# A change to a kernel

A Trainium2 kernel in raw Bass. Each change is traced through the code before it is run; then its result is given, and at the end why.

## The inputs

From the reference program:

~~~python
D_MODEL = 1024
BATCH = 1
SEQ = 256
DEPTH = 2
CHUNK = 64
SB_BLOCK = 128
EPS = 1e-6
GLA_HEADS = 4
GLA_HEAD_K = 64
GLA_HEAD_V = 128
GLA_DK = GLA_HEADS * GLA_HEAD_K
GLA_DV = GLA_HEADS * GLA_HEAD_V
GLA_GATE_RANK = 16
GLA_GATE_NORMALIZER = 16.0
SB_HEADS = 8
SB_HEAD_DIM = 64
SB_D = SB_HEADS * SB_HEAD_DIM
MIX_WIDTH = GLA_DV + SB_D
IN_WIDTH = 2 * GLA_DK + 2 * GLA_DV + GLA_GATE_RANK + 3 * SB_D
CONV_WIDTH = 31
D_FF = -(-8 * D_MODEL // (3 * 256)) * 256
N_EVEN = (DEPTH + 1) // 2
N_ODD = DEPTH // 2
DEPTH_2 = 1
GRID_W = 64
CTX_LEN = 256
MLA_HEADS = 4
MLA_Q_LORA = 256
MLA_KV_LORA = 128
MLA_NOPE = 128
MLA_ROPE = 64
MLA_V = 128
MLA_WIDTH = MLA_HEADS * MLA_V
ROPE_BASE = 10000.0
ATTN_BLOCK = 128
HG_HEADS = 4
HG_K = 128
HG_V = 64
HG_WIDTH = HG_HEADS * HG_V
HG_CHUNK = 64
FN_GROUPS = 4
FN_GROUP_DIM = 64
FN_WIDTH = FN_GROUPS * FN_GROUP_DIM
MIX_WIDTH_2 = MLA_WIDTH + HG_WIDTH + FN_WIDTH
FFN_HIDDEN = -(-8 * D_MODEL // (3 * 256)) * 256
O_CQ = 0
def setup_inputs(seed=0):
    out = dict(first_inputs(seed))
    for name, value in second_inputs(seed + 1).items():
        if name != "x":
            out[name + "_2"] = value
    return out
def setup_inputs(seed=0):
    import zlib
    import numpy as np
    out = dict(_drawn_inputs(seed))
    spreads = {}
    factors = {'hy_sb_q_norm': 4.834,
     'hy_sb_k_norm': 5.265,
     'cv_b_pw1': 5.537,
     'cv_b_dw': 2.832,
     'cv_ln_b': 5.964,
     'cv_b_pw2': 3.645,
     'ctx_2': 3.852,
     'b_mod_2': 2.721,
     'norm1_g_2': 8.0,
     'norm2_g_2': 16.706,
     'q_norm_g_2': 8.0,
     'kv_norm_g_2': 8.0,
     'hg_norm_g_2': 8.0}
    for name, (base, spread) in spreads.items():
        noise = np.random.default_rng([zlib.crc32(name.encode()), seed]).standard_normal(out[name].shape)
        drawn = base * np.exp(spread * noise) if base else spread * noise
        out[name] = __import__('jax').numpy.asarray(drawn.astype(out[name].dtype))
    for name, factor in factors.items():
        out[name] = (out[name] * factor).astype(out[name].dtype)
    return out
~~~

## The kernel

This version passes the check below. Parts that the changes do not touch are left out, as marked.

~~~python
from contextlib import ExitStack
import numpy as np
P = 128
D, T, KT = 1024, 256, 8
FT = 22
BLK = 16
UNIT = BLK * P
SLOTS, RAW_SLOTS = 3, 2
CHUNK = 64
TAPS = 31
EPS = 1e-6
N_IN1, N_OUT, N_PW1, N_IN2 = 12, 4, 8, 11
N_FFN = 33
MODB = 48
# ... lines 15 to 17 left out
U_FFN = [U_OUT1 + N_OUT, 0, 0]
U_PW1 = U_FFN[0] + N_FFN
U_PW2 = U_PW1 + N_PW1
# ... lines 21 to 34 left out
CST = {"ones": (0, 128), "blk": (128, 128), "ident": (256, 128)}
# ... lines 36 to 46 left out
def program(nc, A):
# ... lines 48 to 51 left out
    with ExitStack() as ctx:
        sems = {}
        def S(name):
            if name not in sems:
                sems[name] = ctx.enter_context(nc.semaphore(name))
            return sems[name]
        base = -(-nc.sbuf_base // 64) * 64
        def at(name, kib, cols, dt=F32, parts=P):
            return nc.alloc_sbuf_tensor_at(name, [parts, cols], dt, offset=base + int(kib * 1024))
        raw = at("raw", 0, RAW_SLOTS * UNIT)[:, :].rearrange("p (s n) -> p s n", s=RAW_SLOTS)
        w_hi = at("w_hi", 16, SLOTS * UNIT, F32R)[:, :].rearrange("p (s n) -> p s n", s=SLOTS)
        w_lo = at("w_lo", 40, SLOTS * UNIT, F32R)[:, :].rearrange("p (s n) -> p s n", s=SLOTS)
# ... lines 64 to 67 left out
        HN = at("HN", 112, KT * T)[:, :].rearrange("p (k t) -> p k t", k=KT)
# ... lines 69 to 78 left out
        cst2 = at("cst2", 190, N_CS2)[:, :]
# ... lines 80 to 82 left out
        def prm(name, i=0, n=1):
            return par[:, PAR[name][0] + i:PAR[name][0] + i + n]
        ones, blk, ident = (cst[:, CST[n][0]:CST[n][0] + 128] for n in ("ones", "blk", "ident"))
        def c2(name):
            return cst2[:, CS2[name][0]:CS2[name][0] + CS2[name][1]]
        PS = ctx.enter_context(nc.psum_tensor("PS", [P, 8, 512], F32))[:, :, :]
        def banks(a, b):
            return PS[:, a:b, :].rearrange("p b n -> p (b n)")
        PROJ = at("PROJ", 156, N_IN1 * 512)[:, :].rearrange("p (u n) -> p u n", u=N_IN1)
        QKN = at("QKN", 180, 4 * 512)[:, :]
# ... lines 93 to 115 stand in the diff
        CTX = at("CTX", 168, KT * T)[:, :].rearrange("p (k t) -> p k t", k=KT)
        MU = at("MU", 176, T)[:, :]
        ZF = at("ZF", 156, 4096)[:, :].rearrange("p (d s h t) -> p d s h t", d=2, s=2, h=4)
# ... lines 119 to 134 left out
        MXS = at("MXS", 130, 32)[:, :]
# ... lines 136 to 165 left out
        def split_hi(act, u, slot, rslot, n):
            act.wait_ge(S(f"raw_loaded{rslot}"), n * 16)
            if not (isinstance(u, int) and u < SLOTS):
                act.wait_ge(S("unit_done"), u - (SLOTS - 1))
            nc.scalar.activation(w_hi[:, slot, :], raw[:, rslot, :], ACT.Copy).then_inc(S("hi_done"), 1)
        def split_lo(dve, u, slot, rslot):
            dve.wait_ge(S("hi_done"), u + 1)
            dve.tensor_tensor(w_lo[:, slot, :], raw[:, rslot, :], w_hi[:, slot, :].bitcast(F32),
                              ALU.subtract).then_inc(S("lo_done"), 1)
        def hi(act, u):
            if u < UNITS:
                split_hi(act, u, u % SLOTS, u % RAW_SLOTS, u // RAW_SLOTS + 1)
        def lo(dve, u):
            if u < UNITS:
                split_lo(dve, u, u % SLOTS, u % RAW_SLOTS)
# ... lines 181 to 186 left out
        def feature_unit(slot, outs, src, wait_k=None):
            for nb in range(2):
                for k in range(KT):
                    if nb == 0 and wait_k is not None:
                        wait_k(k)
                    H, L = wblk(slot, nb * KT + k)
                    last = split_mm(outs[nb], H, L, a_hi[:, k, src, :], a_lo[:, k, src, :], k == 0, k == KT - 1)
            return last
        def token_unit(slot, outs):
            for s, t, out in outs:
                for k in range(KT):
                    wh, wl = (w[:, slot, k * 256:(k + 1) * 256] for w in (w_hi, w_lo))
                    xh, xl = (a[:, k, s, t * P:(t + 1) * P] for a in (a_hi, a_lo))
                    nc.tensor.matmul(out, xh, wh, start=k == 0, stop=False)
                    nc.tensor.matmul(out, xl, wh, start=False, stop=False)
                    last = nc.tensor.matmul(out, xh, wl, start=False, stop=k == KT - 1)
            return last
# ... lines 204 to 287 left out
        def out_units_pe(pe, u0, event, update):
            for j in range(N_OUT):
# ... lines 290 to 293 left out
                outs = [PS[:, 4 + j % 2, nb * T:(nb + 1) * T] for nb in range(2)]
# ... lines 295 to 297 left out
        def ffn_pe(pe, f, event):
            u0 = U_FFN[f]
# ... lines 300 to 303 left out
            def gate_up(u, slot, fb, j, first=False):
# ... lines 305 to 307 left out
                outs = [PS[:, 4 + fb, g * T:(g + 1) * T] for g in range(2)]
                feature_unit(slot, outs, 0, (lambda k: wait_act(pe, event, k)) if first else None)\
                    .then_inc(S("unit_done"), 1)
            def down(u, slot, j, par_):
                pe.wait_ge(S("lo_done"), u + 1)
                for kk in range(2):
                    pe.wait_ge(S("h_lo_done"), (j + f * PAIRS) * 2 + kk + 1)
                    for nb in range(KT):
                        H, L = wblk(slot, kk * KT + nb)
# ... lines 317 to 331 left out
        def ffn_act(act, f):
            u0 = U_FFN[f]
# ... lines 334 to 355 left out
        def ffn_dve(dve, f, gate=None):
            u0 = U_FFN[f]
# ... lines 358 to 382 left out
            dve.wait_ge(S("unit_done"), u0 + N_FFN)
            for j in range(4):
                if gate is None:
                    ks = slice(2 * j, 2 * j + 2)
                    dve.tensor_tensor(X[:, ks, :], X[:, ks, :], PS[:, j, :].rearrange("p (k t) -> p k t", k=2),
                                      ALU.add).then_inc(S("x_updated"), 1)
                else:
                    for e in range(2):
                        k = 2 * j + e
# ... lines 392 to 400 stand in the diff
        @block.sync
        def _(sp):
            sp.dma_start(X.rearrange("p k t -> p (k t)"), A["xT"]).then_inc(S("x_loaded"), 16)
            for u in range(RAW_SLOTS):
                sp.dma_start(raw[:, u, :], raw_ap(u)).then_inc(S(f"raw_loaded{u}"), 16)
            with sp.Fori(0, UNITS // RAW_SLOTS - 1) as i:
                for s in range(RAW_SLOTS):
                    sp.wait_ge(S("lo_done"), i * RAW_SLOTS + (s + 1))
                    sp.dma_start(raw[:, s, :], raw_ap(i * RAW_SLOTS + (RAW_SLOTS + s)))\
                        .then_inc(S(f"raw_loaded{s}"), 16)
            sp.wait_ge(S("norm_hn"), 64)
            sp.dma_start(A["out"], HN.rearrange("p k t -> p (k t)")).then_inc(S("out_stored"), 16)
            sp.wait_ge(S("out_stored"), 16)
        @block.tensor
        def _(pe):
            def mod_blocks(a, b):
                for m in range(a, b):
                    pe.wait_ge(S(f"mod_loaded{m % 2}"), 16 * (m // 2 + 1))
                    if m == 0:
                        pe.wait_ge(S("csl_done"), 1)
                    for k in range(KT):
                        i = nc.tensor.matmul(PS[:, 7, 2 * m:2 * m + 2], modraw[:, m % 2, k * P:(k + 1) * P],
# ... lines 423 to 429 stand in the diff
                pe.wait_ge(S("norm_hn"), k + 1)
# ... lines 431 to 470 stand in the diff
                    i = nc.tensor.matmul(
                        PS[half(h % 2), n % 2, ((n // 2) * 2 + h // 2) * P:((n // 2) * 2 + h // 2 + 1) * P],
                        KTOK[r, (n // 2) * T + h * 64:(n // 2) * T + h * 64 + 64],
# ... lines 474 to 479 stand in the diff
                    i = nc.tensor.matmul(PS[:, 2 + h % 2, (h // 2) * T + n * 64:(h // 2) * T + n * 64 + 64],
                                         ST[half(h % 2), n, h // 2, :],
# ... lines 482 to 535 stand in the diff
                if j >= 2:
                    pe.wait_ge(S("cu_done"), j - 1)
# ... lines 538 to 552 stand in the diff
            norm_pe(pe, 4)
            norm_pe(pe, 5)
            pe.wait_ge(S("x_updated"), 16)
            for j in range(5):
                u = U_IN2 + j
                pe.wait_ge(S("lo_done"), u + 1)
                if j >= 2:
                    pe.wait_ge(S("in2_read"), j - 1)
                if j == 0:
                    pe.wait_ge(S("act_lo"), ACT_LO["mix2"] + 4)
                b = 2 * (j % 2)
                feature_unit(u % SLOTS, [PS[:, b + nb, :].rearrange("p (s t) -> p s t", s=2) for nb in range(2)],
                             slice(0, 2)).then_inc(S("unit_done"), 1)
            pe.wait_ge(S("lo_done"), U_IN2 + 6)
# ... lines 567 to 726 left out
            nc.tensor.matmul(PS[:, 3, :], blk, SQO, start=True, stop=True).then_inc(S("hg_oss"), 1)
# ... lines 728 to 731 left out
        @block.scalar
        def _(act):
# ... lines 734 to 741 stand in the diff
            for u in range(3):
# ... lines 743 to 756 stand in the diff
                                         bias=prm("bgate", a))
            i.then_inc(S("gate_read"), 1)
            act.wait_ge(S("gate_read"), 1)
# ... lines 760 to 807 stand in the diff
                    act.wait_ge(S("sb_o"), 4)
                else:
                    act.wait_ge(S("sb_o_read"), 2 * (j - 1))
# ... lines 811 to 819 stand in the diff
                if j >= 2:
# ... lines 821 to 826 stand in the diff
            for j in range(2):
                act.wait_ge(S("ln_d"), j + 1)
                nc.scalar.activation(SQ[:, 4 * j:4 * j + 4, :], HN[:, 4 * j:4 * j + 4, :], ACT.Square)\
                    .then_inc(S("ln_sq"), 1)
            act.wait_ge(S("ln_ss"), 1)
            nc.scalar.activation(RS, PS[:, 6, T:2 * T], ACT.Ln, scale=1.0 / D, bias=prm_eps).then_inc(S("ln_a"), 1)
            act.wait_ge(S("ln_a"), 1)
            nc.scalar.activation(RS, RS, ACT.Exp, scale=-0.5).then_inc(S("ln_a"), 1)
# ... lines 835 to 897 left out
            scale = 192 ** -0.5
            def ml_exp(i):
# ... lines 900 to 904 left out
                nc.scalar.activation(PR[:, i % 2, :], PS[:, (1, 3)[i % 2], :], ACT.Exp, scale=scale,
                                     bias=MXS[:, i:i + 1], accum_out=MXS[:, 8 + i:9 + i]).then_inc(S("ml_exp"), 1)
# ... lines 907 to 957 left out
            nc.scalar.activation(RSO, PS[:, 3, :], ACT.Ln, scale=1.0 / 64, bias=prm_eps).then_inc(S("hg_r"), 1)
            act.wait_ge(S("hg_r"), 2)
            nc.scalar.activation(RSO, RSO, ACT.Exp, scale=-0.5).then_inc(S("hg_r"), 1)
# ... lines 961 to 964 left out
            for j in range(N_OUT):
                hi(act, U_OUT2 + j + 2)
            norm_act(act, 6, lambda k: MOD[:, 24 + k, 0:1], after=SILU)
            ffn_act(act, 2)
            norm_act(act, 7, split=False, before=LN_EXP)
        @block.vector
# ... lines 971 to 995 stand in the diff
                dve.tensor_scalar(LA[:, a * T:(a + 1) * T], PS[:, 3, a * T:(a + 1) * T], prm("bgate", a), 0.0,
                                  ALU.add, ALU.min).then_inc(S("gate_read"), 1)
            dve.wait_ge(S("gate_read"), 3)
# ... lines 999 to 1004 stand in the diff
            dve.tensor_tensor(KEND.rearrange("p (m c) -> p m c", c=CHUNK),
# ... lines 1006 to 1019 stand in the diff
                for a in range(2):
                    U = PS[:, n % 2, ((n // 2) * 2 + a) * P:((n // 2) * 2 + a + 1) * P]
                    if n == 0:
                        dve.tensor_copy(ST[:, 0, a, :], U).then_inc(S("state_done"), 1)
                    else:
# ... lines 1025 to 1038 stand in the diff
            rg = RSG.rearrange("p (a e t) -> p a e t", a=2, e=2)
# ... lines 1040 to 1068 stand in the diff
            def plain(j):
                ks = slice(2 * j, 2 * j + 2)
                dve.tensor_tensor(X[:, ks, :], X[:, ks, :], PS[:, 4 + j % 2, :].rearrange("p (k t) -> p k t", k=2),
                                  ALU.add).then_inc(S("x_updated"), 1)
            residual_units(U_OUT1, plain)
            norm_dve(dve, 1, lambda k: prm("ffnn0", k))
            ffn_dve(dve, 0)
# ... lines 1076 to 1099 stand in the diff
                dve.tensor_tensor(HN[:, ks, :], HN[:, ks, :], MU.unsqueeze(1).to_broadcast([P, 4, T]), ALU.subtract)\
                    .then_inc(S("ln_d"), 1)
            dve.wait_ge(S("ln_a"), 2)
            for k in range(KT):
                dve.scalar_tensor_tensor(HN[:, k, :], HN[:, k, :], prm("lng", k), RS, ALU.mult, ALU.mult)\
                    .then_inc(S("ln_n"), 1)
            for j in range(4):
                ks = slice(2 * j, 2 * j + 2)
                dve.wait_ge(S("cv_hi"), j + 1)
                dve.tensor_tensor(a_lo[:, ks, 0, :], SQ[:, ks, :], a_hi[:, ks, 0, :].bitcast(F32), ALU.subtract)\
                    .then_inc(S("act_lo"), 1)
# ... lines 1111 to 1298 left out
            for a in range(2):
                dve.scalar_tensor_tensor(OH[:, a * T:(a + 1) * T], OH[:, a * T:(a + 1) * T], prm("hgg", a),
                                         RSO[:, a * T:(a + 1) * T], ALU.mult, ALU.mult).then_inc(S("hg_f"), 1)
            dve.wait_ge(S("hg_f"), 5)
            dve.tensor_tensor(MIX[:, 4:6, :].rearrange("p k t -> p (k t)"), OH, ZG, ALU.mult).then_inc(S("hg_out"), 1)
            mix_split_dve(dve, 1)
            def gated(j):
                for e in range(2):
                    k = 2 * j + e
                    i = dve.scalar_tensor_tensor(X[:, k, :], PS[:, 4 + j % 2, e * T:(e + 1) * T], MOD[:, 16 + k, 0:1],
                                                 X[:, k, :], ALU.mult, ALU.add)
# ... lines 1310 to 1312 left out
            ffn_dve(dve, 2, lambda k: MOD[:, 40 + k, 0:1])
            norm_dve(dve, 7, lambda k: prm("fing", k), split=False)
        @block.gpsimd
# ... lines 1316 to 1328 stand in the diff
    return a.reshape(k // P, P, n // P, P).transpose(2, 0, 1, 3)
def _feature_units(blocks):
    b = np.stack(blocks)
    return b.reshape(-1, BLK, P, P).transpose(0, 2, 1, 3).reshape(-1, P, UNIT)
def _token_units(w):
    return w.reshape(KT, P, -1, 256).transpose(2, 1, 0, 3).reshape(-1, P, UNIT)
def _ffn_units(wg, wu, wd):
    g, u = _tiles(wg), _tiles(wu)
    d = wd.reshape(FT, P, KT, P).transpose(0, 2, 1, 3)
# ... lines 1338 to 1345 left out
def _constants():
    ones = np.ones((P, P), np.float32)
    blk = np.kron(np.eye(2, dtype=np.float32), np.ones((64, 64), np.float32))
    cst = np.concatenate([ones, blk, np.eye(P, dtype=np.float32)], 1)
    i = np.arange(P)
    after = (i[:, None] > i[None, :]).astype(np.float32)
    before = (i[:, None] < i[None, :]).astype(np.float32)
# ... lines 1353 to 1359 left out
    masks.append(np.eye(P, dtype=bool))
# ... lines 1361 to 1381 left out
def _lay_out(v):
# ... lines 1383 to 1394 left out
    cq, ckv, kr, hq, hff, hfb, hi, hg, fn = (w2[:, a:b] for a, b in zip(c[:-1], c[1:]))
# ... lines 1396 to 1426 left out
def kernel(**inputs):
# ... lines 1428 to 1432 left out
    A = {k: nc.dram_tensor(k, a.shape, mybir.dt.float32, kind="ExternalInput").ap() for k, a in arrays.items()}
    A["out"] = nc.dram_tensor("out", (P, KT * T), mybir.dt.float32, kind="ExternalOutput").ap()
# ... lines 1435 to 1438 left out
~~~

## The check

Each version is built for the chip and then run in the instruction-level simulator with its race detector on. The run must end, and the outputs must be finite and agree with the reference within bounds. A version can fail by a data race, a semaphore race, a deadlock, NaN or inf, wrong values, a read of memory that it has not written, or a refusal by the build. The simulator fills memory that was never written with NaN and refuses most reads of bytes that still belong to an earlier tile.

## Change 1, to the kernel above

~~~diff
--- before.py
+++ after.py
@@ -93,23 +93,26 @@
         csb = at("csb", 188, N_CSB)[:, :]
         tri, sbmask = csb[:, 0:128], csb[:, 128:512]
         GLR = at("GLR", 131, T, F32, 16)[:, :]
-        LA = at("LA", 73, 512)[:, :]
-        GE = at("GE", 75, 512)[:, :]
-        CUM = at("CUM", 77, 512)[:, :]
         RESET = at("RESET", 120, 512)[:, :]
-        KEND = at("KEND", 81, 512)[:, :]
-        KTOK = at("KTOK", 83, 512)[:, :]
-        DEC = at("DEC", 85, 8)[:, :]
-        ST = at("ST", 86, 1024)[:, :].rearrange("p (n a v) -> p n a v", n=4, a=2)
-        OG = at("OG", 90, 1024)[:, :]
-        OR = at("OR", 94, 1024)[:, :]
-        RSG = at("RSG", 98, 1024)[:, :]
+        LA = at("LA", 122, 512)[:, :]
+        GE = at("GE", 124, 512)[:, :]
+        CUM = at("CUM", 126, 512)[:, :]
+        KEND = at("KEND", 128, 512)[:, :]
+        KTOK = at("KTOK", 190, 512)[:, :]
+        DEC = at("DEC", 192, 8)[:, :]
+        ST = at("ST", 193, 1024)[:, :].rearrange("p (n a v) -> p n a v", n=4, a=2)
+        OG = at("OG", 198, 1024)[:, :]
+        OR = at("OR", 202, 1024)[:, :]
+        RSG = at("RSG", 152, 1024)[:, :]
         SQF = at("SQF", 104, 2048)[:, :]
         RSF = at("RSF", 112, 2048)[:, :]
-        SBL = at("SBL", 120, 768)[:, :].rearrange("p (e n) -> p e n", e=2)
-        SBK = at("SBK", 123, 768)[:, :].rearrange("p (e n) -> p e n", e=2)
-        SBM = at("SBM", 126, 768)[:, :].rearrange("p (e n) -> p e n", e=2)
-        SBZ = at("SBZ", 129, 768)[:, :].rearrange("p (e n) -> p e n", e=2)
+        SBZ = at("SBZ", 104, 3 * 768)[:, :].rearrange("p (g e n) -> p g e n", g=3, e=2)
+        SBL = at("SBL", 114, 2 * 768)[:, :].rearrange("p (g e n) -> p g e n", g=2, e=2)
+        SBK = at("SBK", 121, 768)[:, :].rearrange("p (e n) -> p e n", e=2)
+        SBM = at("SBM", 125, 2 * 768)[:, :].rearrange("p (g e n) -> p g e n", g=2, e=2)
+        PE_TILES = (5, 6, 7)
+        RING = 24
+        DG = at("DG", 120, RING * P)[:, :].rearrange("p (n m) -> p n m", n=RING)
         PADT = T + 32
         CU = at("CU", 156, KT * PADT)[:, :].rearrange("p (k t) -> p k t", k=KT)
         SIG = at("SIG", 166, 2 * T)[:, :].rearrange("p (f t) -> p f t", f=2)
@@ -392,9 +395,11 @@
                         i = dve.scalar_tensor_tensor(X[:, k, :], PS[:, j, e * T:(e + 1) * T], gate(k), X[:, k, :],
                                                      ALU.mult, ALU.add)
                     i.then_inc(S("x_updated"), 1)
-        tick = at("tick", 207.125, 8)[:, :]
         epsc = at("epsc", 207.1875, 2)[:, :]
         prm_eps = epsc[:, 0:1]
+        QK_BANK = (6, 6, 4, 5)
+        TAP_GAP = 12
+        MOD_EARLY = 28
         def half(e):
             return slice(64 * e, 64 * e + 64)
         block = ctx.enter_context(nc.Block())
@@ -423,7 +428,7 @@
                                              CSL[:, k, :], start=k == 0, stop=k == KT - 1)
                     i.then_inc(S("mod_done"), 1)
             pe.wait_ge(S("cst_loaded"), 16)
-            pe.wait_ge(S("memset_done"), 4)
+            pe.wait_ge(S("memset_done"), 3)
             norm_pe(pe, 0)
             pe.wait_ge(S("par_loaded"), 16)
             for k in range(KT):
@@ -431,40 +436,46 @@
                 i = nc.tensor.matmul(PS[0:16, 3, 0:T], par[:, PAR["wglr"][0] + 16 * k:PAR["wglr"][0] + 16 * k + 16],
                                      HN[:, k, :], start=k == 0, stop=k == KT - 1)
             i.then_inc(S("glr_mm"), 1)
-            with pe.Fori(0, 2) as i:
-                for q in range(6):
-                    pe.wait_ge(S("lo_done"), i * 6 + (q + 1))
-                    pe.wait_ge(S(f"bank{4 + q % 2}_free"), i * 3 + (q // 2 + 1))
-                    if q == 0:
-                        pe.wait_ge(S("act_lo"), 4)
-                    b = 4 + q % 2
-                    outs = [PS[:, b, t * T:(t + 1) * T] for t in range(2)]
-                    if q < 2:
-                        last = token_unit(q % SLOTS, [(0, t, outs[t]) for t in range(2)])
-                    else:
-                        last = feature_unit(q % SLOTS, outs, 0)
-                    last.then_inc(S("unit_done"), 1)
+            def in1(u):
+                pe.wait_ge(S("lo_done"), u + 1)
+                if u == 0:
+                    pe.wait_ge(S("act_lo"), 4)
+                if u >= 2:
+                    pe.wait_ge(S(f"proj{u % 2}_copied"), u // 2)
+                outs = [PS[:, 4 + u % 2, t * T:(t + 1) * T] for t in range(2)]
+                if u in (0, 1, 6, 7):
+                    last = token_unit(u % SLOTS, [(0, t, outs[t]) for t in range(2)])
+                else:
+                    last = feature_unit(u % SLOTS, outs, 0)
+                last.then_inc(S("unit_done"), 1)
+            def qk_ss(j):
+                pe.wait_ge(S("qk_sq"), j + 1)
+                if j == 0:
+                    pe.wait_ge(S("norm_rs"), 1)
+                if j == 1:
+                    pe.wait_ge(S("qk_rs"), 1)
+                if j >= 2:
+                    pe.wait_ge(S(f"proj{j % 2}_copied"), 6)
+                nc.tensor.matmul(PS[:, QK_BANK[j], :], blk, SQF[:, j * 512:(j + 1) * 512], start=True, stop=True)\
+                    .then_inc(S("qk_ss"), 1)
+            for u in range(6):
+                in1(u)
             pe.wait_ge(S("glr_done"), 1)
             for a in range(2):
                 i = nc.tensor.matmul(PS[:, 3, a * T:(a + 1) * T],
                                      par[0:16, PAR["wgate2"][0] + a * P:PAR["wgate2"][0] + (a + 1) * P],
                                      GLR, start=True, stop=True)
             i.then_inc(S("gate_mm"), 1)
-            for j in range(4):
-                pe.wait_ge(S("qk_sq"), j + 1)
-                if j == 3:
-                    pe.wait_ge(S("gate_read"), 3)
-                i = nc.tensor.matmul(PS[:, j, :], blk, SQF[:, j * 512:(j + 1) * 512], start=True, stop=True)
-                i.then_inc(S("qk_ss"), 1)
-            mod_blocks(0, 8)
+            in1(6)
+            in1(7)
             pe.wait_ge(S("kend_done"), 1)
             for t in range(2):
                 for a in range(2):
-                    i = nc.tensor.transpose(PS[:, 4, (t * 2 + a) * P:(t * 2 + a + 1) * P],
+                    i = nc.tensor.transpose(PS[:, 2, (t * 2 + a) * P:(t * 2 + a + 1) * P],
                                             KEND[:, a * T + t * P:a * T + (t + 1) * P], ident)
             i.then_inc(S("ktok_mm"), 1)
+            in1(8)
             pe.wait_ge(S("ktok_done"), 1)
-            pe.wait_ge(S("qk_rs"), 1)
             for n in range(4):
                 for h in range(4):
                     r = half(n % 2)
@@ -474,6 +485,8 @@
                         PROJ[r, h // 2, (n // 2) * T + (h % 2) * P:(n // 2) * T + (h % 2 + 1) * P],
                         start=True, stop=True)
             i.then_inc(S("upd_mm"), 1)
+            in1(9)
+            pe.wait_ge(S("gate_read"), 3)
             for n in range(4):
                 pe.wait_ge(S("state_done"), 2 * n + 2)
                 for h in range(4):
@@ -482,54 +495,71 @@
                                          PROJ[half(h % 2), 3, (h // 2) * T + n * 64:(h // 2) * T + n * 64 + 64],
                                          start=True, stop=True)
             i.then_inc(S("og_mm"), 1)
+            qk_ss(0)
+            in1(10)
             pe.wait_ge(S("og_sq"), 1)
             for e in range(2):
                 i = nc.tensor.matmul(PS[:, e, :], ones, OR[:, e * 512:(e + 1) * 512], start=True, stop=True)
             i.then_inc(S("og_ss"), 1)
+            qk_ss(1)
+            in1(11)
+            qk_ss(2)
+            qk_ss(3)
             def sb_z(g):
                 if g == 0:
-                    pe.wait_ge(S("qkn_done"), 2)
-                    pe.wait_ge(S("og_rs"), 2)
+                    pe.wait_ge(S("qkn_done"), 3)
+                    pe.wait_ge(S("og_rs"), 1)
+                if g == 1:
+                    pe.wait_ge(S("og_done"), 1)
+                if g == 2:
+                    pe.wait_ge(S("qkn_done"), 4)
                 if g >= 2:
-                    pe.wait_ge(S("sb_lz2"), g - 1)
+                    pe.wait_ge(S("sb_v"), 3 * g - 3)
                 for e in range(2):
                     r, b = half(e), 2 * (g % 2) + e
                     kT, qT = QKN[r, g * T:(g + 1) * T], QKN[r, 1024 + g * T:1024 + (g + 1) * T]
                     nc.tensor.matmul(PS[:, b, 0:256], kT[:, 0:P], qT, start=True, stop=True)
                     i = nc.tensor.matmul(PS[:, b, 256:384], kT[:, P:T], qT[:, P:T], start=True, stop=True)
                 i.then_inc(S("sb_z"), 1)
-            sb_z(0)
-            for g in range(4):
-                if g < 3:
-                    sb_z(g + 1)
+            def sb_between(g):
                 pe.wait_ge(S("sb_keep"), g + 1)
                 if g == 0:
-                    pe.wait_ge(S("bank5_free"), 7)
-                    pe.wait_ge(S("ktok_done"), 1)
+                    pe.wait_ge(S("qk_rs"), 7)
                 else:
                     pe.wait_ge(S("sb_lz2"), g)
                 for e in range(2):
-                    nc.tensor.matmul(PS[:, 4 + e, 0:384], tri, SBM[:, e, :], start=True, stop=False)
-                    i = nc.tensor.matmul(PS[:, 4 + e, 128:256], ones, SBM[:, e, 256:384], start=False, stop=True)
+                    nc.tensor.matmul(PS[:, 4 + e, 0:384], tri, SBM[:, g % 2, e, :], start=True, stop=False)
+                    i = nc.tensor.matmul(PS[:, 4 + e, 128:256], ones, SBM[:, g % 2, e, 256:384],
+                                         start=False, stop=True)
                 i.then_inc(S("sb_between"), 1)
+            def sb_out(g):
                 pe.wait_ge(S("sb_w"), g + 1)
                 if g:
                     pe.wait_ge(S("sb_o_read"), g)
-                else:
-                    pe.wait_ge(S("norm_rs"), 1)
                 for e in range(2):
                     hcol = (g * 2 + e) * 64
                     v = [PROJ[:, 6 + hcol // 256, t * T + hcol % 256:t * T + hcol % 256 + 64] for t in range(2)]
-                    nc.tensor.matmul(PS[half(e), 6, 0:256], v[0], SBZ[:, e, 0:256], start=True, stop=False)
-                    i = nc.tensor.matmul(PS[half(e), 6, 128:256], v[1], SBZ[:, e, 256:384], start=False, stop=True)
+                    nc.tensor.matmul(PS[half(e), 6, 0:256], v[0], SBZ[:, g % 3, e, 0:256], start=True, stop=False)
+                    i = nc.tensor.matmul(PS[half(e), 6, 128:256], v[1], SBZ[:, g % 3, e, 256:384],
+                                         start=False, stop=True)
                 i.then_inc(S("sb_o"), 1)
+            sb_z(0)
+            sb_z(1)
+            for g in range(6):
+                if g < 4:
+                    sb_between(g)
+                mod_blocks(4 * g, 4 * g + 4)
+                if g < 2:
+                    sb_z(g + 2)
+                if 1 <= g < 5:
+                    sb_out(g - 1)
             pe.wait_ge(S("sb_lz2"), 4)
             out_units_pe(pe, U_OUT1, "o1", 0)
             norm_pe(pe, 1)
-            mod_blocks(8, 12)
+            mod_blocks(24, 26)
             ffn_pe(pe, 0, "ffn0")
             norm_pe(pe, 2)
-            mod_blocks(12, 16)
+            mod_blocks(26, MOD_EARLY)
             for j in range(N_PW1):
                 u = U_PW1 + j
                 pe.wait_ge(S("lo_done"), u + 1)
@@ -538,15 +568,26 @@
                 outs = [PS[:, 4 + j % 2, g * T:(g + 1) * T] for g in range(2)]
                 feature_unit(u % SLOTS, outs, 0, (lambda k: wait_act(pe, "mix1", k)) if j == 0 else None)\
                     .then_inc(S("unit_done"), 1)
-                mod_blocks(16 + 4 * j, 20 + 4 * j)
+            for i_, k in enumerate(PE_TILES):
+                pe.wait_ge(S("cu_done"), k + 1)
+                for j in range(TAPS):
+                    n = i_ * TAPS + j
+                    pe.wait_ge(S("diag_built"), n + 1)
+                    nc.tensor.matmul(PS[:, i_, 0:T], DG[:, n % RING, :], CU[:, k, j:j + T], start=j == 0,
+                                     stop=j == TAPS - 1).then_inc(S("diag_used"), 1)
             for k in range(KT):
-                pe.wait_ge(S("cv_done"), k + 1)
+                if k in PE_TILES:
+                    pe.wait_ge(S("cv_pe_done"), PE_TILES.index(k) + 1)
+                elif k in (0, 2):
+                    pe.wait_ge(S("tap_done"), (2 if k == 0 else 5) * TAPS)
                 i = nc.tensor.matmul(PS[:, 6, 0:T], ones, HN[:, k, :], start=k == 0, stop=k == KT - 1)
             i.then_inc(S("ln_sum"), 1)
+            mod_blocks(MOD_EARLY, MOD_EARLY + 4)
             for k in range(KT):
                 pe.wait_ge(S("ln_sq"), k // 4 + 1)
                 i = nc.tensor.matmul(PS[:, 6, T:2 * T], ones, SQ[:, k, :], start=k == 0, stop=k == KT - 1)
             i.then_inc(S("ln_ss"), 1)
+            mod_blocks(MOD_EARLY + 4, MODB)
             out_units_pe(pe, U_PW2, "cv", 2)
             norm_pe(pe, 3)
             ffn_pe(pe, 1, "ffn1")
@@ -734,8 +775,7 @@
             act.dma_start(par, A["par"]).then_inc(S("par_loaded"), 16)
             act.dma_start(cst, A["cst"]).then_inc(S("cst_loaded"), 16)
             act.dma_start(csb, A["csb"]).then_inc(S("csb_loaded"), 16)
-            act.dma_start(cst2, A["cst2"]).then_inc(S("cst2_loaded"), 16)
-            act.wait_ge(S("memset_done"), 4)
+            act.wait_ge(S("memset_done"), 3)
             act.wait_ge(S("par_loaded"), 16)
             nc.scalar.activation(CSL.rearrange("p k c -> p (k c)"), prm("c2", 0, 16), ACT.Silu).then_inc(S("csl_done"), 1)
             norm_act(act, 0, before=LN_EXP)
@@ -743,14 +783,24 @@
                 hi(act, u)
             act.wait_ge(S("glr_mm"), 1)
             nc.scalar.activation(GLR, PS[0:16, 3, 0:T], ACT.Copy).then_inc(S("glr_done"), 1)
-            with act.Fori(0, 2) as i:
-                for q in range(6):
-                    if q % 2 == 0:
-                        act.wait_ge(S("unit_done"), i * 6 + (q + 1))
-                        nc.scalar.activation(PROJ[:, bass.ds(i * 6 + q, 1), :].rearrange("p a n -> p (a n)"),
-                                             PS[:, 4, :], ACT.Copy).then_inc(S("bank4_free"), 1)
-                    w = q + 3
-                    split_hi(act, i * 6 + w, w % SLOTS, w % RAW_SLOTS, i * 3 + (w // RAW_SLOTS + 1))
+            def copy_proj(u):
+                act.wait_ge(S("unit_done"), u + 1)
+                nc.scalar.activation(PROJ[:, u, :], PS[:, 4, :], ACT.Copy).then_inc(S("proj0_copied"), 1)
+            def qk_square(j):
+                act.wait_ge(S(f"proj{j % 2}_copied"), (8 + j) // 2 + 1)
+                nc.scalar.activation(SQF[:, j * 512:(j + 1) * 512], PROJ[:, 8 + j, :], ACT.Square)\
+                    .then_inc(S("qk_sq"), 1)
+            def qk_rstd(j):
+                r = RSF[:, j * 512:(j + 1) * 512]
+                act.wait_ge(S("qk_ss"), j + 1)
+                nc.scalar.activation(r, PS[:, QK_BANK[j], :], ACT.Ln, scale=1.0 / 64, bias=prm_eps)\
+                    .then_inc(S("qk_rs"), 1)
+                act.wait_ge(S("qk_rs"), 2 * j + 1)
+                nc.scalar.activation(r, r, ACT.Exp, scale=-0.5).then_inc(S("qk_rs"), 1)
+            for u in range(6):
+                if u % 2 == 0:
+                    copy_proj(u)
+                hi(act, u + 3)
             act.wait_ge(S("gate_mm"), 1)
             for a in range(2):
                 i = nc.scalar.activation(GE[:, a * T:(a + 1) * T], PS[:, 3, a * T:(a + 1) * T], ACT.Abs,
@@ -760,48 +810,67 @@
             nc.scalar.activation(GE, GE, ACT.Exp, scale=-1.0).then_inc(S("gate_act"), 1)
             act.wait_ge(S("gate_act"), 1)
             nc.scalar.activation(GE, GE, ACT.Ln, bias=1.0).then_inc(S("gate_act"), 1)
-            for j in range(4):
-                if j == 0:
-                    act.wait_ge(S("bank4_free"), 7)
-                    act.wait_ge(S("bank5_free"), 7)
-                nc.scalar.activation(SQF[:, j * 512:(j + 1) * 512], PROJ[:, 8 + j, :], ACT.Square)\
-                    .then_inc(S("qk_sq"), 1)
             act.wait_ge(S("gla_diff"), 1)
             nc.scalar.activation(KEND, KEND, ACT.Exp, scale=1.0 / 16).then_inc(S("gla_exp"), 1)
             nc.scalar.activation(DEC, CUM.rearrange("p (m c) -> p m c", c=CHUNK)[:, :, CHUNK - 1], ACT.Exp,
                                  scale=1.0 / 16).then_inc(S("gla_exp"), 1)
-            act.wait_ge(S("qk_ss"), 4)
-            nc.scalar.activation(RSF, banks(0, 4), ACT.Ln, scale=1.0 / 64, bias=prm_eps).then_inc(S("qk_rs"), 1)
-            act.wait_ge(S("qk_rs"), 1)
-            nc.scalar.activation(RSF, RSF, ACT.Exp, scale=-0.5).then_inc(S("qk_rs"), 1)
-            act.wait_ge(S("ktok_mm"), 1)
-            nc.scalar.activation(KTOK, PS[:, 4, :], ACT.Copy).then_inc(S("ktok_done"), 1)
+            copy_proj(6)
+            hi(act, 9)
+            act.wait_ge(S("proj1_copied"), 3)
             nc.scalar.activation(RSG, PROJ[:, 4:6, :].rearrange("p a n -> p (a n)"), ACT.Exp, scale=-1.0)\
                 .then_inc(S("r_exp"), 1)
+            hi(act, 10)
+            act.wait_ge(S("ktok_mm"), 1)
+            nc.scalar.activation(KTOK, PS[:, 2, :], ACT.Copy).then_inc(S("ktok_done"), 1)
+            copy_proj(8)
+            qk_square(0)
+            hi(act, 11)
+            hi(act, 12)
+            qk_square(1)
             act.wait_ge(S("og_mm"), 1)
             nc.scalar.activation(OG, banks(2, 4), ACT.Copy, scale=CHUNK ** -0.5).then_inc(S("og_done"), 1)
             act.wait_ge(S("og_done"), 1)
             nc.scalar.activation(OR, OG, ACT.Square).then_inc(S("og_sq"), 1)
+            qk_rstd(0)
+            copy_proj(10)
+            qk_square(2)
+            hi(act, 13)
             act.wait_ge(S("og_ss"), 1)
             nc.scalar.activation(OR, banks(0, 2), ACT.Ln, scale=1.0 / P, bias=prm_eps).then_inc(S("og_rs"), 1)
             act.wait_ge(S("og_rs"), 1)
             nc.scalar.activation(OR, OR, ACT.Exp, scale=-0.5).then_inc(S("og_rs"), 1)
-            def zps(g):
-                b = 2 * (g % 2)
-                return PS[:, b:b + 2, 0:384]
-            for g in range(4):
+            qk_rstd(1)
+            qk_square(3)
+            qk_rstd(2)
+            qk_rstd(3)
+            def sb_log(g):
+                l = SBL[:, g % 2]
                 act.wait_ge(S("sb_z"), g + 1)
-                if g:
-                    act.wait_ge(S("sb_keep"), g)
-                nc.scalar.activation(SBL, zps(g), ACT.Abs, scale=0.125).then_inc(S("sb_a"), 1)
+                if g >= 2:
+                    act.wait_ge(S("sb_keep"), g - 1)
+                nc.scalar.activation(l, PS[:, 2 * (g % 2):2 * (g % 2) + 2, 0:384], ACT.Abs, scale=0.125)\
+                    .then_inc(S("sb_a"), 1)
                 act.wait_ge(S("sb_a"), 3 * g + 1)
-                nc.scalar.activation(SBL, SBL, ACT.Exp, scale=-1.0).then_inc(S("sb_a"), 1)
+                nc.scalar.activation(l, l, ACT.Exp, scale=-1.0).then_inc(S("sb_a"), 1)
                 act.wait_ge(S("sb_a"), 3 * g + 2)
-                nc.scalar.activation(SBL, SBL, ACT.Ln, bias=1.0).then_inc(S("sb_a"), 1)
+                nc.scalar.activation(l, l, ACT.Ln, bias=1.0).then_inc(S("sb_a"), 1)
+            def sb_weights(g):
                 act.wait_ge(S("sb_lz2"), g + 1)
-                nc.scalar.activation(SBZ, SBZ, ACT.Exp).then_inc(S("sb_exp"), 1)
+                nc.scalar.activation(SBZ[:, g % 3], SBZ[:, g % 3], ACT.Exp).then_inc(S("sb_exp"), 1)
+            def sb_store(g):
                 act.wait_ge(S("sb_o"), g + 1)
                 nc.scalar.activation(MIX[:, 4 + g, :], PS[:, 6, 0:T], ACT.Copy).then_inc(S("sb_o_read"), 1)
+            act.wait_ge(S("qkn_done"), 4)
+            act.wait_ge(S("gla_out"), 1)
+            for g in range(6):
+                if g < 4:
+                    sb_log(g)
+                if g == 0:
+                    hi(act, 14)
+                if 1 <= g < 5:
+                    sb_weights(g - 1)
+                if g >= 2:
+                    sb_store(g - 2)
             def mix1_ready(act, j):
                 if j < 2:
                     act.wait_ge(S("gla_out"), 1)
@@ -811,9 +880,16 @@
             mix_split_act(act, 0, mix1_ready)
             for j in range(1, N_OUT):
                 hi(act, U_OUT1 + j + 2)
+            act.dma_start(cst2, A["cst2"]).then_inc(S("cst2_loaded"), 16)
             norm_act(act, 1, after=SILU)
             ffn_act(act, 0)
             norm_act(act, 2, before=LN_EXP, after=SIGMOID)
+            def diagonal(n):
+                k, j = PE_TILES[n // TAPS], n % TAPS
+                if n >= RING:
+                    act.wait_ge(S("diag_used"), n - RING + 1)
+                nc.scalar.activation(DG[:, n % RING, :], ident, ACT.Copy, scale=prm("wdw", k * TAPS + j))\
+                    .then_inc(S("diag_built"), 1)
             for j in range(N_PW1):
                 hi(act, U_PW1 + j + 2)
                 act.wait_ge(S("unit_done"), U_PW1 + j + 1)
@@ -821,6 +897,18 @@
                     act.wait_ge(S("cu_done"), j - 1)
                 nc.scalar.activation(SIG[:, j % 2, :], PS[:, 4 + j % 2, T:2 * T], ACT.Sigmoid,
                                      bias=prm("bpw1", 8 + j)).then_inc(S("sig_done"), 1)
+                for n in range(RING // N_PW1 * j, RING // N_PW1 * (j + 1)):
+                    diagonal(n)
+            i_ = 0
+            for n in range(RING, RING + len(PE_TILES) * TAPS):
+                if n < len(PE_TILES) * TAPS:
+                    diagonal(n)
+                if n - RING + 1 == TAPS * (i_ + 1):
+                    act.wait_ge(S("diag_used"), TAPS * (i_ + 1))
+                    k = PE_TILES[i_]
+                    nc.scalar.activation(HN[:, k, :], PS[:, i_, 0:T], ACT.Identity, bias=prm("bdw", k))\
+                        .then_inc(S("cv_pe_done"), 1)
+                    i_ += 1
             table(LN_EXP)
             act.wait_ge(S("ln_sum"), 1)
             nc.scalar.activation(MU, PS[:, 6, 0:T], ACT.Copy, scale=1.0 / D).then_inc(S("ln_mu"), 1)
@@ -971,25 +1059,25 @@
         def _(dve):
             dve.memset(zero, 0.0).then_inc(S("memset_done"), 1)
             dve.memset(epsc, EPS).then_inc(S("memset_done"), 1)
-            dve.memset(tick, 0.0).then_inc(S("memset_done"), 1)
             dve.memset(RESET, 1.0).then_inc(S("memset_done"), 1)
-            dve.wait_ge(S("memset_done"), 4)
+            dve.wait_ge(S("memset_done"), 3)
             dve.memset(RESET.rearrange("p (m c) -> p m c", c=CHUNK)[:, :, 0:1], 0.0).then_inc(S("memset_done"), 1)
-            dve.wait_ge(S("memset_done"), 5)
-            dve.memset(tick[:, 1:2], 0.0).then_inc(S("bank4_free"), 1)
-            dve.memset(tick[:, 0:1], 0.0).then_inc(S("bank5_free"), 1)
             dve.wait_ge(S("par_loaded"), 16)
             norm_dve(dve, 0, lambda k: prm("mixn0", k))
             for u in range(3):
                 lo(dve, u)
-            with dve.Fori(0, 2) as i:
-                for q in range(6):
-                    if q % 2 == 1:
-                        dve.wait_ge(S("unit_done"), i * 6 + (q + 1))
-                        dve.tensor_copy(PROJ[:, bass.ds(i * 6 + q, 1), :].rearrange("p a n -> p (a n)"),
-                                        PS[:, 5, :]).then_inc(S("bank5_free"), 1)
-                    w = q + 3
-                    split_lo(dve, i * 6 + w, w % SLOTS, w % RAW_SLOTS)
+            def copy_proj(u):
+                dve.wait_ge(S("unit_done"), u + 1)
+                dve.tensor_copy(PROJ[:, u, :], PS[:, 5, :]).then_inc(S("proj1_copied"), 1)
+            def qk_norm(j):
+                dve.wait_ge(S("qk_rs"), 2 * j + 2)
+                dve.scalar_tensor_tensor(QKN[:, j * 512:(j + 1) * 512], PROJ[:, 8 + j, :],
+                                         prm(("sbk", "sbq")[j // 2]), RSF[:, j * 512:(j + 1) * 512], ALU.mult,
+                                         ALU.mult).then_inc(S("qkn_done"), 1)
+            for u in range(6):
+                if u % 2 == 1:
+                    copy_proj(u)
+                lo(dve, u + 3)
             dve.wait_ge(S("gate_mm"), 1)
             dve.wait_ge(S("gate_read"), 1)
             for a in range(2):
@@ -999,6 +1087,7 @@
             dve.wait_ge(S("gate_act"), 2)
             dve.tensor_tensor(LA, LA, GE, ALU.subtract).then_inc(S("gla_dve"), 1)
             dve.wait_ge(S("gla_dve"), 1)
+            dve.wait_ge(S("memset_done"), 4)
             dve.tensor_tensor_scan(CUM, RESET, LA, 0.0, ALU.mult, ALU.add).then_inc(S("gla_dve"), 1)
             dve.wait_ge(S("gla_dve"), 2)
             cum = CUM.rearrange("p (m c) -> p m c", c=CHUNK)
@@ -1006,14 +1095,17 @@
                               cum[:, :, CHUNK - 1:CHUNK].to_broadcast([P, 8, CHUNK]), cum, ALU.subtract)\
                 .then_inc(S("gla_diff"), 1)
             dve.wait_ge(S("gla_exp"), 1)
-            dve.wait_ge(S("bank4_free"), 7)
+            dve.wait_ge(S("proj0_copied"), 2)
             dve.tensor_tensor(KEND, KEND, PROJ[:, 2, :], ALU.mult).then_inc(S("kend_done"), 1)
-            dve.wait_ge(S("qk_rs"), 2)
-            for j, g in enumerate(("sbk", "sbq")):
-                dve.scalar_tensor_tensor(QKN[:, j * 1024:(j + 1) * 1024],
-                                         PROJ[:, 8 + 2 * j:10 + 2 * j, :].rearrange("p a n -> p (a n)"), prm(g),
-                                         RSF[:, j * 1024:(j + 1) * 1024], ALU.mult, ALU.mult)\
-                    .then_inc(S("qkn_done"), 1)
+            lo(dve, 9)
+            copy_proj(7)
+            lo(dve, 10)
+            dve.wait_ge(S("r_exp"), 1)
+            dve.tensor_scalar(RSG, RSG, 1.0, None, ALU.add).then_inc(S("r_dve"), 1)
+            dve.wait_ge(S("r_dve"), 1)
+            dve.reciprocal(RSG, RSG).then_inc(S("r_dve"), 1)
+            dve.wait_ge(S("r_dve"), 2)
+            dve.tensor_tensor(RSG, RSG, PROJ[:, 4:6, :].rearrange("p a n -> p (a n)"), ALU.mult).then_inc(S("r_dve"), 1)
             dve.wait_ge(S("upd_mm"), 1)
             dve.wait_ge(S("gla_exp"), 2)
             for n in range(4):
@@ -1025,14 +1117,15 @@
                         dve.wait_ge(S("state_done"), 2 * n + a - 1)
                         dve.scalar_tensor_tensor(ST[:, n, a, :], ST[:, n - 1, a, :], DEC[:, a * 4 + n:a * 4 + n + 1], U,
                                                  ALU.mult, ALU.add).then_inc(S("state_done"), 1)
-            dve.wait_ge(S("r_exp"), 1)
-            dve.tensor_scalar(RSG, RSG, 1.0, None, ALU.add).then_inc(S("r_dve"), 1)
-            dve.wait_ge(S("r_dve"), 1)
-            dve.reciprocal(RSG, RSG).then_inc(S("r_dve"), 1)
-            dve.wait_ge(S("r_dve"), 2)
-            dve.tensor_tensor(RSG, RSG, PROJ[:, 4:6, :].rearrange("p a n -> p (a n)"), ALU.mult).then_inc(S("r_dve"), 1)
+            lo(dve, 11)
+            copy_proj(9)
+            lo(dve, 12)
+            qk_norm(0)
+            lo(dve, 13)
             dve.wait_ge(S("og_rs"), 2)
             dve.scalar_tensor_tensor(OG, OG, prm("glan"), OR, ALU.mult, ALU.mult).then_inc(S("r_dve"), 1)
+            qk_norm(1)
+            copy_proj(11)
             dve.wait_ge(S("r_dve"), 4)
             og = OG.rearrange("p (e a t) -> p a e t", e=2, a=2)
             mx = MIX[:, 0:4, :].rearrange("p (a e) t -> p a e t", a=2)
@@ -1040,29 +1133,50 @@
             for a in range(2):
                 i = dve.tensor_tensor(mx[:, a], og[:, a], rg[:, a], ALU.mult)
             i.then_inc(S("gla_out"), 1)
+            qk_norm(2)
+            qk_norm(3)
             dve.wait_ge(S("csb_loaded"), 16)
             mb = sbmask.unsqueeze(1).to_broadcast([P, 2, 384])
-            for g in range(4):
-                b = 2 * (g % 2)
-                z = PS[:, b:b + 2, 0:384]
+            def sb_keep(g):
+                z = PS[:, 2 * (g % 2):2 * (g % 2) + 2, 0:384]
                 dve.wait_ge(S("sb_a"), 3 * g + 3)
+                if g:
+                    dve.wait_ge(S("sb_v"), 3 * g)
+                    dve.wait_ge(S("sb_keep"), g)
                 dve.tensor_scalar(SBK, z, 0.125, 0.0, ALU.mult, ALU.max).then_inc(S("sb_v"), 1)
                 dve.wait_ge(S("sb_v"), 3 * g + 1)
-                dve.scalar_tensor_tensor(SBK, SBK, -1.0, SBL, ALU.mult, ALU.subtract).then_inc(S("sb_v"), 1)
+                dve.scalar_tensor_tensor(SBK, SBK, -1.0, SBL[:, g % 2], ALU.mult, ALU.subtract).then_inc(S("sb_v"), 1)
                 dve.wait_ge(S("sb_v"), 3 * g + 2)
-                if g:
-                    dve.wait_ge(S("sb_o"), g)
-                dve.tensor_tensor(SBM, SBK, mb, ALU.mult).then_inc(S("sb_keep"), 1)
-                dve.scalar_tensor_tensor(SBZ, z, 0.125, SBK, ALU.mult, ALU.add).then_inc(S("sb_v"), 1)
+                if g >= 2:
+                    dve.wait_ge(S("sb_between"), g - 1)
+                dve.tensor_tensor(SBM[:, g % 2], SBK, mb, ALU.mult).then_inc(S("sb_keep"), 1)
+                if g == 3:
+                    dve.wait_ge(S("sb_o"), 1)
+                dve.scalar_tensor_tensor(SBZ[:, g % 3], z, 0.125, SBK, ALU.mult, ALU.add).then_inc(S("sb_v"), 1)
+            def sb_add(g):
                 dve.wait_ge(S("sb_v"), 3 * g + 3)
                 dve.wait_ge(S("sb_between"), g + 1)
-                dve.tensor_tensor(SBZ, SBZ, PS[:, 4:6, 0:384], ALU.add).then_inc(S("sb_lz2"), 1)
+                dve.tensor_tensor(SBZ[:, g % 3], SBZ[:, g % 3], PS[:, 4:6, 0:384], ALU.add).then_inc(S("sb_lz2"), 1)
+            def sb_mask(g):
+                w = SBZ[:, g % 3].rearrange("p e (b n) -> p e b n", b=3)[:, :, 0:3:2, :]
+                m = sbmask.rearrange("p (b n) -> p b n", b=3)[:, 0:3:2, :].unsqueeze(1).to_broadcast([P, 2, 2, P])
                 dve.wait_ge(S("sb_exp"), g + 1)
-                dve.tensor_tensor(SBZ, SBZ, mb, ALU.mult).then_inc(S("sb_w"), 1)
+                dve.tensor_tensor(w, w, m, ALU.mult).then_inc(S("sb_w"), 1)
+            for g in range(6):
+                if g < 4:
+                    sb_keep(g)
+                if g == 1:
+                    lo(dve, 14)
+                if g >= 2:
+                    sb_mask(g - 2)
+                if 1 <= g < 5:
+                    sb_add(g - 1)
             mix_split_dve(dve, 0)
             def residual_units(u0, add):
                 for j in range(N_OUT):
                     if not (u0 == U_OUT1 and j == 0):
+                        if u0 == U_PW2 and j == 0:
+                            dve.wait_ge(S("lo_done"), u0 + 2)
                         lo(dve, u0 + j + 2)
                     dve.wait_ge(S("unit_done"), u0 + j + 1)
                     add(j)
@@ -1076,24 +1190,31 @@
             norm_dve(dve, 2, lambda k: prm("mixn1", k))
             dve.memset(CU[:, :, 0:TAPS - 1], 0.0).then_inc(S("cu_zero"), 1)
             dve.wait_ge(S("cu_zero"), 1)
-            for p in range(KT // 2):
-                for k in (2 * p, 2 * p + 1):
-                    lo(dve, U_PW1 + k + 2)
-                    dve.wait_ge(S("sig_done"), k + 1)
-                    dve.scalar_tensor_tensor(CU[:, k, TAPS - 1:TAPS - 1 + T], PS[:, 4 + k % 2, 0:T], prm("bpw1", k),
-                                             SIG[:, k % 2, :], ALU.add, ALU.mult).then_inc(S("cu_done"), 1)
+            def gate(k):
+                dve.wait_ge(S("sig_done"), k + 1)
+                dve.scalar_tensor_tensor(CU[:, k, TAPS - 1:TAPS - 1 + T], PS[:, 4 + k % 2, 0:T], prm("bpw1", k),
+                                         SIG[:, k % 2, :], ALU.add, ALU.mult).then_inc(S("cu_done"), 1)
+            n, gated_ = 0, 0
+            for group in ((0, 1), (2, 3, 4)):
+                while gated_ <= group[-1]:
+                    gate(gated_)
+                    gated_ += 1
+                dve.wait_ge(S("cu_done"), group[-1] + 1)
                 for j in range(TAPS):
-                    for k in (2 * p, 2 * p + 1):
-                        n = 2 * TAPS * p + 2 * j + k % 2
+                    for k in group:
                         u, w = CU[:, k, j:j + T], prm("wdw", k * TAPS + j)
                         if j == 0:
-                            dve.wait_ge(S("cu_done"), k + 1)
                             dve.tensor_scalar(HN[:, k, :], u, w, prm("bdw", k), ALU.mult, ALU.add)\
                                 .then_inc(S("tap_done"), 1)
                         else:
-                            dve.wait_ge(S("tap_done"), n - 1 - 2 * p)
+                            dve.wait_ge(S("tap_done"), n - len(group) + 1)
                             i = dve.scalar_tensor_tensor(HN[:, k, :], u, w, HN[:, k, :], ALU.mult, ALU.add)
-                            i.then_inc(S("tap_done") if j < TAPS - 1 else S("cv_done"), 1)
+                            i.then_inc(S("tap_done"), 1)
+                        n += 1
+                        if n % TAP_GAP == 0 and gated_ < KT:
+                            gate(gated_)
+                            gated_ += 1
+            dve.wait_ge(S("tap_done"), (KT - len(PE_TILES)) * TAPS)
             dve.wait_ge(S("ln_mu"), 1)
             for j in range(2):
                 ks = slice(4 * j, 4 * j + 4)
@@ -1316,13 +1437,22 @@
         def _(pool):
             for m in range(2):
                 pool.dma_start(modraw[:, m, :], A["wmod"][m]).then_inc(S(f"mod_loaded{m}"), 16)
-            with pool.Fori(0, MODB // 2 - 1) as i:
+            def load_mod(i):
                 for m in range(2):
                     pool.wait_ge(S("mod_done"), i * 2 + (m + 1))
                     pool.dma_start(modraw[:, m, :], A["wmod"][bass.ds(i * 2 + (2 + m), 1)].rearrange("a p n -> (a p) n"))\
                         .then_inc(S(f"mod_loaded{m}"), 16)
+            with pool.Fori(0, MOD_EARLY // 2) as i:
+                load_mod(i)
             pool.wait_ge(S("x_updated"), 4)
             pool.dma_start(CTX.rearrange("p k t -> p (k t)"), A["ctxT"]).then_inc(S("ctx_loaded"), 16)
+            for u in range(U_PW1 + 2, U_PW1 + N_PW1 + 2):
+                pool.wait_ge(S("hi_done"), u + 1)
+                pool.wait_ge(S("lo_done"), u)
+                pool.tensor_tensor(w_lo[:, u % SLOTS, :], raw[:, u % RAW_SLOTS, :], w_hi[:, u % SLOTS, :].bitcast(F32),
+                                   ALU.subtract).then_inc(S("lo_done"), 1)
+            with pool.Fori(MOD_EARLY // 2, MODB // 2 - 1) as i:
+                load_mod(i)
     print("semaphores", len(sems))
 def _tiles(a):
     k, n = a.shape
~~~

### Trace

1. Hunks in order.
- Buffers: GLA tiles go to 122–130, 190–206 and 152 KiB; SBZ becomes three slots, SBL and SBM two; DG (24 × 128 floats) is new at 120.
- `tick` goes; QK_BANK, TAP_GAP and MOD_EARLY arrive.
- PE: the `Fori` over 12 units becomes `in1(u)` with proj0/proj1_copied; qk_ss is split into four; SB is pipelined over 6 trips with mod blocks 0–23; conv tiles 5, 6, 7 move to matmuls with DG in banks 0–2.
- ACT: matching copies, squares, rstd, sb_log/weights/store, late cst2 load, diagonals.
- DVE: matching order, taps for groups (0,1) and (2,3,4), interleaved gates.
- Pool: mod loads split at 14, and `lo` for eight PW1 units.

2. Space. SBZ is 3·768·4 = 9216 B, so 104–113; SBL 114–120; SBK 121–124; SBM 125–131; DG 12288 B, so 120–132. OR ends at 206, below epsc at 207.1875. Nothing live together overlaps in the printed names. What sits at 152–156 in lines 69–78 is left out.

3. Is RSF (112–120) still read when SBL and SBZ overwrite it? ACT has `act.wait_ge(S("qkn_done"), 4)` before sb_log(0), and SBZ is written after sb_a, hence after it too. SQF's last PE reader is qk_ss(3), before qk_rs 8 and so before qkn_done 4. SBM covers CUM and KEND: DVE already passed gla_exp 2, and the KEND transposes precede ktok_done and upd_mm.

4. cst2 at 190 lands on KTOK, DEC, ST and perhaps OG and OR. Its DMA follows the mix_split on ACT. KTOK, DEC and ST are dead by og_mm, OR's matmul by og_ss, and the DVE reads of OG and OR by gla_out; ACT waits for all three. Ordered.

5. Input units by hand. u=2 waits proj0_copied 1 (unit 0), u=7 proj1_copied 3 (unit 5), u=11 proj1_copied 5 (unit 9). ACT does hi 0–2, 3–8, 9, 10, 11, 12, 13, 14; DVE the same set of lo, and residual_units skips unit 14. No unit is lost or doubled.

6. Can PE, ACT and DVE lock here? hi(9) needs unit_done 7, given by in1(6), which needs lo 6 and the copy of unit 4. ACT then waits ktok_mm; PE needs kend_done, issued by DVE before lo(9). PE in1(8) needs lo_done 9, already there. hi(12) needs unit_done 10 from in1(9), which needs lo(10) and copy 7, both before DVE's wait on upd_mm. DVE copy 9 follows lo(11), whose hi(11) comes before ACT's og_mm wait. qk_norm(0) needs qk_ss(0), directly after og_mm. in1(10) needs lo_done 11, in1(11) lo_done 12. qk_norm(1) needs qk_ss(1), before in1(11). qk_square(3) needs copy 11, after qk_norm(1). Every edge points back.

7. Banks. qk_ss(0) uses bank 6 after norm_rs 1; qk_ss(1) reuses it after `qk_rs` 1, the Ln that read it. qk_ss(2) and (3) take banks 4 and 5 after the sixth copy of each. sb_between(0) waits qk_rs 7, which is 2·3+1, the Ln of bank 5; bank 4's was 5. og_mm takes banks 2 and 3 after ktok_done and gate_read 3. sb_z(0) takes 0 and 1 after og_rs 1; sb_z(1) takes 2 and 3 after og_done.

8. Does sb_z read QKN too early? g=0 and 1 need j=0 (k) and j=2 (q): qkn_done 3. g=2 needs j=1 and 3: qkn_done 4. Both waits are printed.

9. SB pipeline. sb_z(2) waits sb_v 3, the third op of keep(0), the last read of its banks. between(1) waits sb_lz2 1, made in DVE trip 1 after keep(1); keep(1) needs sb_a 6 from sb_z(1), issued beforehand. mask(0) in trip 2 follows keep(2), which needs sb_z 3, issued in PE trip 0. out(0) in PE trip 1 needs sb_w 1, so ACT's store(0) in trip 2 follows. keep(3) waits sb_o 1 before reusing SBZ slot 0, and sb_between 2 before SBM slot 1. Last: out(3) in trip 4, store(3) in trip 5. It drains.

10. sb_mask multiplies blocks 0 and 2 only. Block 1 is kT[0:128] against qT[128:256], later queries over earlier keys. A mask of ones there fits the causal form, though line 1353 onward is left out. Operands are SBUF with three free dims on each side.

11. Pool's lo. The first u is U_PW1+2, waiting lo_done U_PW1+2, DVE's last count. The last is U_PW1+9, raising lo_done to U_PW1+10 = U_PW2+2; DVE waits `lo_done` u0+2 before its next lo. So two engines increment one semaphore, but in a forced order. w_lo's old reader is ordered through hi_done, behind unit_done; raw's load through raw_loaded on ACT. Both inputs and the output are SBUF, which is allowed: the Trainium skill's GPSIMD page bars only PSUM.

12. Is Pool stuck before that? Loop 0–13 waits mod_done up to 28, reached by mod_blocks(26, 28) before PW1. It has loaded blocks up to 29. Blocks 30 onward are asked for only after ln_sum, and Pool's eight units wait for nothing behind it. The last trip, i=22, loads 46 and 47. The CTX load now comes earlier, but after norm 2; 168–176 lies past CU (156–165) and SIG (166–168).

13. Gates. n=12, 24, 36, 48, 60 issue gates 2–6, and n=72 gate 7, in group two. The wait cu_done 5 is met. PE unit j waits cu_done j-1, and gate(k) waits sig_done k+1 with no need of later taps. Taps: j=1, k=2 is n=65, waiting tap_done 63, which is k=2's first tap (n=62). Totals 62 and 155 match the PE waits for HN 0–1 and 2–4.

14. Diagonals. n=0–23 need no wait; n=24 waits diag_used 1; n=92 waits 69. The drains occur at n=54, 85 and 116, waiting 31, 62 and 93; range(24, 117) includes 116. PE consumes in the same order, each with diag_built n+1. The matmul gives CU[p, j+t]·wdw per channel, the tap sum; Identity adds bdw. CU's zero pad precedes cu_done on DVE. Copy and Identity sit in every activation set per the Trainium skill's ScalarE page.

15. LayerNorm. PE waits cv_pe_done for tiles 5–7; DVE's subtraction follows ln_mu, which follows ln_sum's reads. ln_ss's `start` in bank 6 comes after ACT read the mean, through ln_d and ln_sq. mod_blocks use bank 7 in between.

16. Memset: three increments, then the RESET column is the fourth, and the scan waits 4. Removed names (tick, bank4_free, bank5_free, cv_done) have no printed user left.

17. Weighing: no fault found. The riskiest access is Pool writing w_lo and sharing lo_done; it is closed by `pool.wait_ge(S("lo_done"), u)` and the DVE wait on u0+2. Remaining doubt is the left-out placements near 152 and 120–132 KiB. The forecast is a pass.

Verdict before the run: it passes the check (chance of passing: 82 in 100).

### Result

The version passed the check.

## Why change 1 passed

A near version deadlocked:

~~~text
DeadlockException: Deadlock detected!
simulate(): machine quiescent with 42 timeline(s) still parked — deadlock:
  core 0 I-5426: parked on SemWait { wait: SyncWait { sync_type: semaphore, id: 142, ant_name: Some("sb_lz2"), wait_mode: sem_ge_imm, wait_value: Some(1), wait_reg: None }, receive_overhead_ns: 8 }
  core 0 I-6692: parked on SemWait { wait: SyncWait { sync_type: semaphore, id: 198, ant_name: Some("hi_done"), wait_mode: sem_ge_imm, wait_value: Some(15), wait_reg: None }, receive_overhead_ns: 7 }
[cut]
~~~

From that version to this one:

~~~diff
--- before.py
+++ after.py
@@ -866,8 +866,8 @@
                 if g < 4:
                     sb_log(g)
+                if g == 0:
+                    hi(act, 14)
                 if 1 <= g < 5:
                     sb_weights(g - 1)
-                if g == 1:
-                    hi(act, 14)
                 if g >= 2:
                     sb_store(g - 2)
~~~

The place most easily broken is unit 14's weight split inside the stick-breaking loops. On DVE, trip 1 runs `sb_keep(1)`, then `lo(dve, 14)`, which waits `hi_done` 15, then `sb_add(0)`, whose increment is the first of `sb_lz2`. On ACT, `sb_weights(0)` in trip 1 waits `sb_lz2` 1.

Each queue runs in order, so `hi(act, 14)` must precede `sb_weights(0)`. The printed lines do this: `if g == 0:` `hi(act, 14)` stands after `sb_log(0)`, one trip earlier. It waits for its raw load and `unit_done` 12, given by `in1(11)`, which does not depend on the loop. So `hi_done` reaches 15, DVE passes `lo(dve, 14)`, and `sb_add(0)` frees ACT.

The near version put `hi(act, 14)` under `g == 1`, after `sb_weights(0)`. Then ACT waits `sb_lz2` 1 while DVE waits `hi_done` 15, and each increment lies behind the other's wait. The message shows both waits, I-5426 on `sb_lz2` 1 and I-6692 on `hi_done` 15. It names no engines and is cut, and `sb_between(1)` on PE also waits `sb_lz2` 1, so I-5426 may be PE's wait; the code gives this cycle all the same.

The deciding rule comes from the code and in-order queues: an increment must not stand behind a wait that depends on it. The simulator pass settles nothing about the chip; no chip run is shown.

The trace in hindsight. The pass was forecast, but the trace never tested the decisive pair. Step 5 lists unit 14 on both engines. Step 6 follows units only to 12, and step 9 runs the loop without `hi(act, 14)` and `lo(dve, 14)`. Nothing sets `hi_done` 15 against `sb_lz2` 1; "It drains" was concluded without them.

Step 6 is false: "in1(9), which needs lo(10)". It waits `lo_done` 10, which `lo(9)` reaches.

Step 9 is false: "the third op of keep(0)". That SBZ write is the fourth instruction, and the third `sb_v` increment.

Step 1 is false in "`lo` for eight PW1 units": Pool's range ends at `U_PW1 + N_PW1 + 1`, so its last two units are the first two of PW2.

Step 10 rests on left-out mask lines and step 2 on left-out placements; the simulator pass clears both for this run.

To carry over. When work of one pipeline is interleaved into another loop on two in-order queues, check for each inserted wait that the increment it needs does not stand, on the other queue, behind a wait which the first queue satisfies only later.
